# A change to a kernel

A Trainium2 kernel in Tile for eight cores. Each change is traced through the code before it is run; then its result is given, and at the end why.

## The inputs

From the reference program:

~~~python
D_MODEL = 1024
BATCH = 1
SEQ = 512
DEPTH = 2
CHUNK = 64
HEAD_DIM = 64
D_MIX = D_MODEL
FOX_HEADS = 4
FOX_W = FOX_HEADS * HEAD_DIM
QUERY_BLOCK = 128
S5_CH = 256
S5_GROUP = 16
S5_GROUPS = S5_CH // S5_GROUP
S5_STATE = 64
S5_LAM_RE_MAX = -1e-4
RET_HEADS = 4
RET_W = RET_HEADS * HEAD_DIM
SWA_HEADS = 4
SWA_KV_HEADS = 2
SWA_Q_W = SWA_HEADS * HEAD_DIM
SWA_KV_W = SWA_KV_HEADS * HEAD_DIM
SWA_WINDOW = 128
SWA_WIN_CHUNKS = SWA_WINDOW // CHUNK
ROPE_THETA = 10000.0
D_FF = 2816
PLE_DIM = 256
RMS_EPS = 1e-6
IN_SPLITS = (FOX_W, FOX_W, FOX_W, FOX_HEADS, S5_CH, RET_W, RET_W, RET_W, RET_W, SWA_Q_W, SWA_KV_W, SWA_KV_W)
D_IN = 3 * FOX_W + FOX_HEADS + S5_CH + 4 * RET_W + SWA_Q_W + 2 * SWA_KV_W
kernel_name = "hybrid_parallel_heads_streaming_encoder"
~~~

The reference program's inputs, by name, type and shape, before any split over the cores:

~~~text
x: bfloat16 [1, 512, 1024]
p: bfloat16 [2, 1, 512, 256]
norm_ff1: bfloat16 [2, 1024]
w1_ff1: bfloat16 [2, 1024, 2816]
w3_ff1: bfloat16 [2, 1024, 2816]
w2_ff1: bfloat16 [2, 2816, 1024]
norm_mix: bfloat16 [2, 1024]
w_in: bfloat16 [2, 1024, 2564]
fox_b_f: bfloat16 [2, 4]
fox_q_gain: bfloat16 [2, 64]
fox_k_gain: bfloat16 [2, 64]
s5_lam_re: bfloat16 [2, 16, 64]
s5_lam_im: bfloat16 [2, 16, 64]
s5_log_dt: bfloat16 [2, 16]
s5_b_re: bfloat16 [2, 16, 64, 16]
s5_b_im: bfloat16 [2, 16, 64, 16]
s5_c_re: bfloat16 [2, 16, 16, 64]
s5_c_im: bfloat16 [2, 16, 16, 64]
s5_d: bfloat16 [2, 256]
s5_w_glu: bfloat16 [2, 256, 256]
s5_b_glu: bfloat16 [2, 256]
swa_q_gain: bfloat16 [2, 64]
swa_k_gain: bfloat16 [2, 64]
swa_sinks: bfloat16 [2, 4]
w_out: bfloat16 [2, 1024, 1024]
norm_ff2: bfloat16 [2, 1024]
w1_ff2: bfloat16 [2, 1024, 2816]
w3_ff2: bfloat16 [2, 1024, 2816]
w2_ff2: bfloat16 [2, 2816, 1024]
norm_ple: bfloat16 [2, 1024]
w_ple_gate: bfloat16 [2, 1024, 1024]
w_ple_proj: bfloat16 [2, 256, 1024]
~~~

## The kernel

This version passes the check below. Parts that the changes do not touch are left out, as marked.

~~~python
import numpy as np
import ml_dtypes
from concourse import mybir
import concourse.bass as bass
BF = mybir.dt.bfloat16
F32 = mybir.dt.float32
F16 = mybir.dt.float16
AF = mybir.ActivationFunctionType
OP = mybir.AluOpType
AX = mybir.AxisListType
CORES = ("core_a", "core_b", "hbm")
GROUPS = [list(range(8))]
NEG = -1.0e30
EPS = 1e-6
FOX, RET, SWA, S5 = 0, 1, 2, 3
TYPE_ROW0 = {FOX: 0, S5: 256, RET: 512, SWA: 768}
def input_shard_spec():
    spec = {}
    for n in ("w1_ff1", "w3_ff1", "w1_ff2", "w3_ff2"):
        spec[n] = (None, None, CORES)
    for n in ("w2_ff1", "w2_ff2"):
        spec[n] = (None, CORES, None)
    for n in ("s5_lam_re", "s5_lam_im", "s5_log_dt", "s5_b_re", "s5_b_im", "s5_c_re", "s5_c_im", "s5_d"):
        spec[n] = (None, CORES)
    return spec
def _shared_consts():
# ... lines 27 to 32 left out
    for m in range(128):
        if m % 64 < 32:
            perm[m + 32, m] = -1.0
        else:
            perm[m - 32, m] = 1.0
    q = np.arange(128)[:, None]
    j = np.arange(128)[None, :]
    maskc = np.where(j <= q, 0.0, NEG)
    caus = np.where(q <= j, 1.0, 0.0)
    qc = np.arange(128)[:, None] // 64
    kc = (np.arange(256)[None, :] - 128) // 64
    maska = np.where((kc <= qc) & (kc >= qc - 1), 0.0, NEG)
    z = np.zeros((128, 4, 224))
# ... lines 46 to 50 left out
C_ID, C_ONES, C_BO, C_PERM, C_MASKC, C_CAUS, C_MASKA, C_Z = 0, 128, 256, 384, 512, 640, 768, 1024
C_LEN = 1024 + 896
def _rope_tab():
    inv = 1.0 / (10000.0 ** (np.arange(0, 64, 2, dtype=np.float64) / 64))
    ang = np.arange(512, dtype=np.float64)[None, :] * inv[:, None]
    return np.cos(ang), np.sin(ang)
def _rope12():
    c, s = _rope_tab()
    out = np.zeros((128, 2, 512))
    for o in (0, 32, 64, 96):
        out[o:o + 32, 0] = c
        out[o:o + 32, 1] = s
    return out.astype(np.float16)
def _rope_ret():
    c, s = _rope_tab()
    t = np.arange(512, dtype=np.float64)[None, :]
    res = np.zeros((4, 128, 2, 512))
    for h in range(4):
        lg = np.log1p(-np.exp2(-5.0 - h))
        for blk, f in ((0, np.exp(lg * t)), (64, np.exp(-lg * t) * 0.125)):
            for o in (0, 32):
                res[h, blk + o:blk + o + 32, 0] = c * f
                res[h, blk + o:blk + o + 32, 1] = s * f
    return res.astype(ml_dtypes.bfloat16)
def kernel(tc, ins, outs):
    nc = tc.nc
    out = outs[0]
    V, A, P, T = nc.vector, nc.scalar, nc.gpsimd, nc.tensor
    cst_d = nc.inline_tensor(_shared_consts(), name="cst_d")
    rope12_d = nc.inline_tensor(_rope12(), name="rope12_d")
    ropeR_d = nc.inline_tensor(_rope_ret(), name="ropeR_d")
    pid = nc.sync.partition_id()
    with (
        tc.sbuf_pool(name="per", bufs=1) as per,
        tc.sbuf_pool(name="wk", bufs=2) as wk,
        tc.sbuf_pool(name="sm", bufs=2) as sm,
        tc.psum_pool(name="psu", bufs=2) as psu,
        tc.psum_pool(name="psd", bufs=2) as psd,
        tc.psum_pool(name="psa", bufs=4) as psa,
    ):
        def pt(shape, dt, name):
            return per.tile(shape, dt, name=name)
        def bank(pool, name, dt=F32, n=512):
            t = pool.tile([128, n], dt, name=name, tag="bank")
            return t
        NOSYNC = mybir.DependencyInfo(mybir.DependencyClass.NoSync, mybir.DependencyReason.DATA)
        act_mark = [None]
        act_all = []
        def act(*args, **kw):
            i = A.activation(*args, **kw)
            if act_mark[0] is not None:
                tc.add_manual_dep(i.ins, act_mark[0].ins.name, NOSYNC, reason="act table order")
            act_all.append(i)
            return i
        def act_table(name):
            i = A.preload_act_table_set(name)
            for j in act_all:
                tc.add_manual_dep(i.ins, j.ins.name, NOSYNC, reason="act table order")
            act_all.clear()
            act_mark[0] = i
# ... lines 111 to 114 left out
        xt = wk.tile([64, 1024], BF, name="xt", tag="rs12", bufs=1)
        nc.sync.dma_start(
            out=xt[:], in_=ins["x"][0].rearrange("(a s) d -> a s d", a=2)[:, bass.ds(pid * 32, 32), :])
        ident = cst[:, C_ID:C_ID + 128]
# ... lines 119 to 123 left out
        maska = cst[:, C_MASKA:C_MASKA + 256]
        id16 = pt([128, 128], F16, "id16")
        V.tensor_copy(id16[:], ident)
        loads = []
        eng_i = [0]
        def wload(dst, src, gate=3):
            i = nc.sync.dma_start(out=dst, in_=src)
            if gate and len(loads) >= gate:
                tc.add_manual_dep(i.ins, loads[-gate].ins.name,
                                  mybir.DependencyInfo(mybir.DependencyClass.Sync, mybir.DependencyReason.DATA),
                                  reason="pace loads")
            loads.append(i)
            return i
        FW = {}
        def load_ffn(l, w, gate=3):
            n = "ff%d" % w
            w1 = wk.tile([128, 8, 352], BF, name="w1_%d_%d" % (l, w), tag="w1", bufs=2)
            w3 = wk.tile([128, 8, 352], BF, name="w3_%d_%d" % (l, w), tag="w3", bufs=2)
            w2 = wk.tile([128, 3, 1024], BF, name="w2_%d_%d" % (l, w), tag="w2", bufs=2)
# ... lines 143 to 152 left out
        MW = {}
        h_ = pid // 2
        kv_ = pid // 4
        def load_mix(l):
            wi = ins["w_in"][l].rearrange("(k p) f -> p k f", p=128)
            w12 = wk.tile([128, 8, 384], BF, name="w12_%d" % l, tag="w12", bufs=1)
            wv = wk.tile([128, 8, 130], BF, name="wv_%d" % l, tag="wv", bufs=1)
# ... lines 160 to 169 left out
            wg = wk.tile([128, 8, 256], BF, name="wg_%d" % l, tag="wg", bufs=1)
# ... lines 171 to 173 left out
        OW = {}
        def load_out(l):
            glu = wk.tile([128, 2, 256], BF, name="glu_%d" % l, tag="glu", bufs=1)
            wload(glu[:], ins["s5_w_glu"][l].rearrange("(k p) f -> p k f", p=128))
            wo = wk.tile([128, 8, 1024], BF, name="wo_%d" % l, tag="wo", bufs=1)
            so = ins["w_out"][l].rearrange("(k p) f -> p k f", p=128)
            for k in range(8):
                wload(wo[:, k], so[:, k])
            OW[l] = (glu, wo)
        PW = {}
        def load_ple(l):
            wpg = wk.tile([128, 8, 1024], BF, name="wpg_%d" % l, tag="wpg", bufs=1)
            so = ins["w_ple_gate"][l].rearrange("(k p) f -> p k f", p=128)
            for k in range(8):
                wload(wpg[:, k], so[:, k])
            wpp = wk.tile([128, 2, 1024], BF, name="wpp_%d" % l, tag="wpp", bufs=1)
            wload(wpp[:], ins["w_ple_proj"][l].rearrange("(k p) f -> p k f", p=128))
            PW[l] = (wpg, wpp)
        load_ffn(0, 1, gate=0)
        rows = pt([128, 128], BF, "rows")
        V.memset(rows[:], 0.0)
        for i, n in enumerate(("norm_mix", "norm_ff2", "norm_ple")):
            nc.sync.dma_start(out=rows[16 * i:16 * i + 16, :], in_=ins[n][:, :].rearrange("l (k p) -> (l k) p", p=128))
        for i, n in enumerate(("fox_q_gain", "fox_k_gain", "swa_q_gain", "swa_k_gain")):
            nc.sync.dma_start(out=rows[64 + 2 * (i // 2):66 + 2 * (i // 2), 64 * (i % 2):64 * (i % 2) + 64], in_=ins[n][:, :])
        nc.sync.dma_start(out=rows[72:76, 0:64], in_=ins["s5_lam_re"].rearrange("l g p -> (l g) p"))
        nc.sync.dma_start(out=rows[76:80, 0:64], in_=ins["s5_lam_im"].rearrange("l g p -> (l g) p"))
        ldt = pt([4, 1], BF, "ldt")
        nc.sync.dma_start(out=ldt[:], in_=ins["s5_log_dt"].rearrange("l (g o) -> (l g) o", o=1))
        nc.sync.dma_start(out=cst[:, 384:C_LEN], in_=cst_d[:, 384:C_LEN])
        nc.sync.dma_start(out=rows[68:72, :], in_=ins["s5_b_glu"][:, :].rearrange("l (k p) -> (l k) p", p=128))
        rope12 = pt([128, 2, 512], F16, "rope12")
        nc.sync.dma_start(out=rope12[:], in_=rope12_d[:, :, :])
        ropeR = pt([128, 2, 512], BF, "ropeR")
        nc.sync.dma_start(out=ropeR[:], in_=ropeR_d[bass.ds(h_, 1)].rearrange("o p a f -> (o p) a f"))
        sinkb = pt([128, 2], BF, "sinkb")
        bfb = pt([128, 2], BF, "bfb")
        for t_, n in ((sinkb, "swa_sinks"), (bfb, "fox_b_f")):
            for l in range(2):
                nc.sync.dma_start(out=t_[:, l:l + 1], in_=ins[n][l:l + 1, bass.ds(h_, 1)].to_broadcast([128, 1]))
        dcol = pt([128, 2], BF, "dcol")
        V.memset(dcol[:], 0.0)
        s5u = pt([128, 4, 16], BF, "s5u")
        s5w = pt([128, 4, 16], BF, "s5w")
        nc.sync.dma_start(out=s5u[0:64], in_=ins["s5_b_re"].rearrange("l g p c -> p (l g) c"))
        nc.sync.dma_start(out=s5u[64:128], in_=ins["s5_b_im"].rearrange("l g p c -> p (l g) c"))
        cn1 = pt([128, 2, 128], BF, "cn1")
        cn2 = pt([128, 2, 128], BF, "cn2")
        V.memset(cn1[:], 0.0)
        V.memset(cn2[:], 0.0)
        nc.sync.dma_start(out=cn1[96:128, :, 0:64], in_=ins["s5_c_re"].rearrange("l g c p -> (g c) l p"))
        nc.sync.dma_start(out=cn1[96:128, :, 64:128], in_=ins["s5_c_im"].rearrange("l g c p -> (g c) l p"))
        nc.sync.dma_start(out=dcol[96:128, :], in_=ins["s5_d"].rearrange("l c -> c l"))
        load_mix(0)
        load_out(0)
        load_ffn(0, 2)
        ptk = []
        for l in range(2):
            t = pt([64, 256], BF, "ptk%d" % l)
            nc.sync.dma_start(
                out=t[:], in_=ins["p"][l, 0].rearrange("(a s) d -> a s d", a=2)[:, bass.ds(pid * 32, 32), :])
            ptk.append(t)
# ... lines 236 to 247 left out
        H = [pt([128, 8, 32], F32, "hA"), pt([128, 8, 32], F32, "hB")]
        px = bank(psu, "px", BF, 1024)
        for k in range(8):
            T.transpose(px[:, k * 64:(k + 1) * 64], xt[:, k * 128:(k + 1) * 128], ident[0:64, 0:64])
        for a in range(2):
            V.tensor_copy(H[a][:], px[:, 0:512].rearrange("p (k a t) -> p a k t", k=8, a=2)[:, a])
        p1 = bank(psd, "prow1", BF, 1024)
        T.transpose(p1[:, 0:16], rows1[:], ident[0:16, 0:16])
        gf1 = pt([128, 16], F32, "gf1")
        V.tensor_copy(gf1[:], p1[:, 0:16])
        colf = pt([128, 128], F32, "colf")
        gcol = pt([128, 4], F32, "gcol")
        nbglu = pt([128, 4], F32, "nbglu")
        sinkf = pt([128, 2], F32, "sinkf")
        bff = pt([128, 2], F32, "bff")
        def small_params():
            V.tensor_copy(rows[96:100, :], ldt[:].to_broadcast([4, 128]))
            prow = bank(psa, "prow", BF, 1024)
            T.transpose(prow[:, 0:128], rows[:], ident)
            V.tensor_copy(colf[:], prow[:, 0:128])
            V.tensor_copy(colf[64:128, 72:80], colf[0:64, 72:80])
            V.tensor_copy(gcol[:], colf[:, 64:68])
            V.tensor_scalar_mul(gcol[0:64], colf[0:64, 64:68], 0.125)
            V.tensor_scalar_mul(nbglu[:], colf[:, 68:72], -1.0)
        def gain(which, l):
            if which == 0:
                return gf1[:, l * 8:l * 8 + 8]
            o = (which - 1) * 16 + l * 8
            return colf[:, o:o + 8]
        def exch(dst, src, rep=None, rea=None, stream=None):
            kw = dict(repeat=rep) if rep else dict(rearrange=rea)
            with tc.collective(replica_groups=GROUPS, shared_outs=[dst], sems=1, stream=stream) as cc:
                (recv,) = cc.sems
                inc = cc.remote_dma_broadcast_einops(dst, src, remote_sem=recv, **kw)
                cc.wait_inc(recv, inc, acquire=[dst])
        def norm(a, which, l, name):
            h = H[a]
            g = gain(which, l)
            sq = sm.tile([128, 8, 32], BF, name="sq", tag="sq")
            V.tensor_tensor(sq[:], h[:], h[:], op=OP.mult)
            ps = bank(psd, "pnorm")
            for k in range(8):
                T.matmul(ps[:, 0:32], lhsT=ones, rhs=sq[:, k, :], start=k == 0, stop=k == 7)
            hg = sm.tile([128, 8, 32], F32, name="hg", tag="hg")
            V.tensor_tensor(hg[:], h[:], g.unsqueeze(2).to_broadcast([128, 8, 32]), op=OP.mult)
            ln = sm.tile([128, 32], F32, name="ln", tag="ln%d" % a)
            act(ln[:], ps[:, 0:32], AF.Ln, bias=epsc[:])
            rs = sm.tile([128, 32], F32, name="rs", tag="rs%d" % a)
            act(rs[:], ln[:], AF.Exp, scale=-0.5)
            xn = sm.tile([128, 8, 32], F16, name="xn", tag="xn%d" % a)
            V.tensor_tensor(xn[:], hg[:], rs[:].unsqueeze(1).to_broadcast([128, 8, 32]), op=OP.mult)
            return xn
        def gather(a, xn):
            X = wk.tile([128, 8, 8, 32], F16, name="X", tag="X%d" % a, bufs=1)
            exch(X[:], xn[:], rep="R p k t -> S p R k t", stream=a)
            return X
        def sigmoid_r(dst, src, n, scale=-1.0, bias=None, tag="sg"):
            e = wk.tile([128, 512], F32, name="sge", tag="sge")
            if bias is None:
                act(e[:, 0:n], src, AF.Exp, scale=scale)
            else:
                for (o, m, b) in bias:
                    act(e[:, o:o + m], src[:, o:o + m], AF.Exp, scale=scale, bias=b)
            V.tensor_scalar(e[:, 0:n], e[:, 0:n], 1.0e18, 1.0, op0=OP.min, op1=OP.add)
            act(e[:, 0:n], e[:, 0:n], AF.Ln)
            act(dst, e[:, 0:n], AF.Exp, scale=-1.0)
        def ffn_up(a, l, w, X):
            w1, w3, w2 = FW[l, w]
            g = wk.tile([128, 3, 256], F16, name="g", tag="g%d" % a, bufs=1)
            for m in range(3):
                sz = 128 if m < 2 else 96
                ps = bank(psu, "pup")
                for i, ww in ((0, w1), (1, w3)):
                    for k in range(8):
                        T.matmul(ps[0:sz, i * 256:(i + 1) * 256], lhsT=ww[:, k, m * 128:m * 128 + sz],
                                 rhs=X[:, :, k, :], start=k == 0, stop=k == 7)
                r = wk.tile([128, 256], F32, name="sgr", tag="sgr")
                sigmoid_r_p(r[0:sz], ps[0:sz, 0:256], sz)
                V.tensor_tensor(r[0:sz], ps[0:sz, 0:256], r[0:sz], op=OP.mult)
                V.tensor_tensor(g[0:sz, m], ps[0:sz, 256:512], r[0:sz], op=OP.mult)
            return g
        def sigmoid_r_p(dst, src, sz):
            e = wk.tile([128, 256], F32, name="sge", tag="sgeP")
            act(e[0:sz], src, AF.Exp, scale=-1.0)
            V.tensor_scalar(e[0:sz], e[0:sz], 1.0e18, 1.0, op0=OP.min, op1=OP.add)
            act(e[0:sz], e[0:sz], AF.Ln)
            act(dst, e[0:sz], AF.Exp, scale=-1.0)
        def ffn_down(a, l, w, g):
            w1, w3, w2 = FW[l, w]
            src = wk.tile([128, 8, 8, 32], F16, name="src", tag="src%d" % a, bufs=1)
            for mm in range(4):
                ps = bank(psd, "pdn")
                for i in range(2):
                    m = mm * 2 + i
                    for k in range(3):
                        sz = 128 if k < 2 else 96
                        T.matmul(ps[:, i * 256:(i + 1) * 256], lhsT=w2[0:sz, k, m * 128:(m + 1) * 128],
                                 rhs=g[0:sz, k, :], start=k == 0, stop=k == 2)
                o = src[:, :, mm * 2:mm * 2 + 2, :].rearrange("p s m t -> p m s t")
                i_ = ps[:].rearrange("p (m s t) -> p m s t", m=2, s=8)
                if mm != 2:
                    act(o, i_, AF.Copy)
                else:
                    V.tensor_copy(o, i_)
            rcv = wk.tile([128, 8, 256], F16, name="rcv", tag="rcv%d" % a, bufs=1)
            exch(rcv[:], src[:].rearrange("p s m t -> p s (m t)"), rea="R p S f -> S p R f", stream=a)
            ps = bank(psd, "psum")
            for r in range(8):
                T.matmul(ps[:, 0:256], lhsT=id16[:], rhs=rcv[:, r, :], start=r == 0, stop=r == 7)
            h = H[a][:].rearrange("p k t -> p (k t)")
            V.scalar_tensor_tensor(h, ps[:, 0:256], 0.5, h, op0=OP.mult, op1=OP.add)
        QF = [pt([66, 256], F16, "QF%d" % a) for a in range(2)]
        QA = [pt([64, 256], F16, "QA%d" % a) for a in range(2)]
        RQ = [pt([64, 256], BF, "RQ%d" % a) for a in range(2)]
        KF = pt([66, 512], F16, "KF")
        KA = pt([64, 512], F16, "KA")
        RK = pt([64, 512], BF, "RK")
        VV = pt([128, 4, 128], F16, "VV")
        c01 = pt([128, 1], F32, "c01")
        def mixer_init():
            for a in range(2):
                V.memset(QF[a][64:66, :], 64.0)
            V.memset(c01[:], 1.0 / 64)
            V.memset(c01[0:1], 0.0)
            V.tensor_copy(sinkf[:], sinkb[:])
            V.tensor_copy(bff[:], bfb[:])
        TAB = {}
        mag = pt([128, 4], F32, "mag")
        s5s = pt([128, 24, 4], F32, "s5s")
        BW, CW, DW = {}, {}, {}
        def s5_scalars():
            s = lambda i: s5s[:, i, :]
            lre, th, dt, k, r, ab = s(0), s(1), s(2), s(3), s(4), s(5)
            lim = colf[:, 76:80]
            act(dt, colf[:, 96:100], AF.Exp)
            V.tensor_scalar_min(lre, colf[:, 72:76], -1e-4)
            V.tensor_tensor(th, lim, dt, op=OP.mult)
            V.tensor_tensor(s(6), lre, dt, op=OP.mult)
            act(mag[:], s(6), AF.Exp)
            MG = 12582912.0
            V.tensor_scalar(k, th, float(1.0 / (2 * np.pi)), MG, op0=OP.mult, op1=OP.add)
            V.tensor_scalar_add(k, k, -MG)
            c1 = 6.28125
            c2 = float(2 * np.pi - 6.28125)
            V.scalar_tensor_tensor(r, k, -c1, th, op0=OP.mult, op1=OP.add)
            V.scalar_tensor_tensor(r, k, -c2, r, op0=OP.mult, op1=OP.add)
            V.tensor_scalar(ab, r, -1.0, None, op0=OP.mult)
            V.tensor_tensor(ab, ab, r, op=OP.max)
            sh, ch, c, sn = s(7), s(8), s(9), s(10)
            act_table("trig_and_small")
            act(sh, r, AF.Sin, scale=0.5)
            act(ch, ab, AF.Sin, scale=-0.5, bias=hpi[:])
            V.scalar_tensor_tensor(s(11), sh, -2.0, sh, op0=OP.mult, op1=OP.mult)
            V.tensor_scalar_add(c, s(11), 1.0)
            V.scalar_tensor_tensor(sn, sh, 2.0, ch, op0=OP.mult, op1=OP.mult)
            V.tensor_tensor(s(12), mag[:], s(11), op=OP.mult)
            V.scalar_tensor_tensor(s(12), mag[:], -1.0, s(12), op0=OP.add, op1=OP.add)
            V.tensor_tensor(s(13), mag[:], sn, op=OP.mult)
            V.tensor_tensor(s(14), lre, lre, op=OP.mult)
            V.tensor_tensor(s(15), lim, lim, op=OP.mult)
            V.tensor_tensor(s(14), s(14), s(15), op=OP.add)
            V.reciprocal(s(14), s(14))
            V.tensor_tensor(s(16), s(12), lre, op=OP.mult)
            V.tensor_tensor(s(17), s(13), lim, op=OP.mult)
            V.tensor_tensor(s(16), s(16), s(17), op=OP.add)
            V.tensor_tensor(s(16), s(16), s(14), op=OP.mult)
            V.tensor_tensor(s(17), s(13), lre, op=OP.mult)
            V.tensor_tensor(s(18), s(12), lim, op=OP.mult)
            V.tensor_tensor(s(17), s(17), s(18), op=OP.subtract)
            V.tensor_tensor(s(17), s(17), s(14), op=OP.mult)
            V.tensor_scalar_mul(s(18), s(16), -1.0)
            V.memset(s5s[0:64, 19, 0:1], -1.0)
            V.memset(s5s[64:128, 19, 0:1], 1.0)
            V.memset(s5s[0:64, 19, 1:2], 1.0)
            V.memset(s5s[64:128, 19, 1:2], -1.0)
        CT = pt([128, 4, 512], F16, "CT")
        ST = pt([128, 4, 512], F16, "ST")
        base = {}
        def s5_base():
            s = lambda i: s5s[:, i, :]
            c_, s_ = s(20), s(21)
            t1 = sm.tile([128, 4, 16], F32, name="tb1", tag="tb1", bufs=1)
            t2 = sm.tile([128, 4, 16], F32, name="tb2", tag="tb2", bufs=1)
            for nm, w in (("b", 16), ("a", 32)):
                C = pt([128, 4, w], F32, "tc_" + nm)
                S = pt([128, 4, w], F32, "ts_" + nm)
                base[nm] = (C, S)
                if nm == "b":
                    V.tensor_copy(c_, s(9))
                    V.tensor_copy(s_, s(10))
                V.memset(C[:, :, 0:1], 1.0)
                V.memset(S[:, :, 0:1], 0.0)
                n = 1
                while n < w:
                    cb = c_.unsqueeze(2).to_broadcast([128, 4, n])
                    sb = s_.unsqueeze(2).to_broadcast([128, 4, n])
                    V.tensor_tensor(t1[:, :, 0:n], C[:, :, 0:n], cb, op=OP.mult)
                    V.tensor_tensor(t2[:, :, 0:n], S[:, :, 0:n], sb, op=OP.mult)
                    V.tensor_tensor(C[:, :, n:2 * n], t1[:, :, 0:n], t2[:, :, 0:n], op=OP.subtract)
                    V.tensor_tensor(t1[:, :, 0:n], S[:, :, 0:n], cb, op=OP.mult)
                    V.tensor_tensor(t2[:, :, 0:n], C[:, :, 0:n], sb, op=OP.mult)
                    V.tensor_tensor(S[:, :, n:2 * n], t1[:, :, 0:n], t2[:, :, 0:n], op=OP.add)
                    V.tensor_tensor(s(22), c_, s_, op=OP.mult)
                    V.tensor_tensor(s(23), s_, s_, op=OP.mult)
                    V.tensor_tensor(c_, c_, c_, op=OP.mult)
                    V.tensor_tensor(c_, c_, s(23), op=OP.subtract)
                    V.tensor_scalar_mul(s_, s(22), 2.0)
                    n *= 2
        def s5_tables(l):
            for lg in (2 * l, 2 * l + 1):
                cb, sb = (x[:, lg, :].unsqueeze(1).to_broadcast([128, 32, 16]) for x in base["b"])
                ca, sa = (x[:, lg, :].unsqueeze(2).to_broadcast([128, 32, 16]) for x in base["a"])
                for out_, x0, y0, x1, y1, op in ((CT, ca, cb, sa, sb, OP.subtract), (ST, sa, cb, ca, sb, OP.add)):
                    t1 = wk.tile([128, 32, 16], F32, name="tt1", tag="rt1", bufs=1)
                    t2 = wk.tile([128, 32, 16], F32, name="tt2", tag="rt2", bufs=1)
                    V.tensor_tensor(t1[:], x0, y0, op=OP.mult)
                    V.tensor_tensor(t2[:], x1, y1, op=OP.mult)
                    V.tensor_tensor(out_[:, lg, :].rearrange("p (a b) -> p a b", a=32), t1[:], t2[:], op=op)
        def s5_weights():
            sgn, nsgn = s5s[:, 19, 0:1], s5s[:, 19, 1:2]
            U, W = s5u, s5w
            V.tensor_copy(W[0:64], U[64:128])
            V.tensor_copy(W[64:128], U[0:64])
            V.tensor_scalar(W[:], W[:], sgn, None, op0=OP.mult)
            V.tensor_copy(cn2[96:128, :, 0:64], cn1[96:128, :, 64:128])
            V.tensor_copy(cn2[96:128, :, 64:128], cn1[96:128, :, 0:64])
            for l in range(2):
                for g in range(2):
                    lg = 2 * l + g
                    kre, kim, nkre = (s5s[:, i, lg:lg + 1] for i in (16, 17, 18))
                    for nm, (x0, c0, x1, c1) in (("b", (U, kre, W, kim)), ("s", (W, nkre, U, kim))):
                        tmp = wk.tile([128, 16], F32, name="btmp", tag="btmp")
                        pad = wk.tile([128, 128], BF, name="bpad", tag="bpad")
                        V.memset(pad[:], 0.0)
                        V.tensor_scalar(tmp[:], x0[:, lg], c0, None, op0=OP.mult)
                        V.scalar_tensor_tensor(pad[:, 96 + 16 * g:112 + 16 * g], x1[:, lg], c1, tmp[:], op0=OP.mult, op1=OP.add)
                        ps = bank(psa, "pbw", BF, 1024)
                        T.transpose(ps[:, 0:128], pad[:], ident)
                        w = pt([128, 128], BF, "BW%s_%d" % (nm, lg))
                        V.tensor_copy(w[:], ps[:, 0:128])
                        BW[nm, lg] = w
                ps = bank(psa, "pcw", BF, 1024)
                T.transpose(ps[:, 0:128], cn1[:, l], ident)
                T.transpose(ps[:, 128:256], cn2[:, l], ident)
                for g in range(2):
                    lg = 2 * l + g
                    w1 = pt([128, 128], BF, "CW1_%d" % lg)
                    w2 = pt([128, 128], BF, "CW2_%d" % lg)
                    V.memset(w1[:], 0.0)
                    V.memset(w2[:], 0.0)
                    o = 96 + 16 * g
                    V.tensor_scalar(w1[:, o:o + 16], ps[:, o:o + 16], nsgn, None, op0=OP.mult)
                    V.tensor_scalar_mul(w2[:, o:o + 16], ps[:, 128 + o:128 + o + 16], -1.0)
                    CW[lg] = (w1, w2)
                df = pt([128, 1], F32, "df%d" % l)
                V.tensor_copy(df[:], dcol[:, l:l + 1])
                dw = pt([128, 128], BF, "DW%d" % l)
                V.tensor_scalar(dw[:], ident, df[:], None, op0=OP.mult)
                DW[l] = dw
        s5carry = {}
        def mix_stage(a, l, X):
# ... lines 509 to 523 left out
            fa = sm.tile([2, 256], F32, name="fa", tag="fa", bufs=1)
            fm = sm.tile([2, 256], F32, name="fm", tag="fm", bufs=1)
# ... lines 526 to 531 left out
            G = sm.tile([2, 256], F32, name="G", tag="G")
            init = 0.0 if a == 0 else s5carry[l, "f"][:, 255:256]
            V.tensor_tensor_scan(G[:], onec[0:2].to_broadcast([2, 256]), fa[:], init, op0=OP.mult, op1=OP.subtract)
            s5carry[l, "f"] = G
            fh = sm.tile([2, 256], F16, name="fh", tag="fh", bufs=1)
            V.tensor_scalar(fh[:], G[:], c01[0:2], None, op0=OP.mult)
            V.scalar_tensor_tensor(KF[64:66, t0:t0 + 256], G[:], 1.0 / 64, fh[:], op0=OP.mult, op1=OP.subtract)
            sq = wk.tile([128, 512], F16, name="sq12", tag="sq12", bufs=1)
            act(sq[:], p12[:], AF.Square, scale=0.25)
            zb = wk.tile([128, 256], F16, name="zb", tag="zb")
            act(zb[:], p12[:, 256:512], AF.Copy, scale=gcol[:, 2 + l:3 + l])
            pn = bank(psa, "pn12")
            T.matmul(pn[:], lhsT=bo, rhs=sq[:], start=True, stop=True)
            rs = wk.tile([128, 512], F32, name="rs12", tag="rs12", bufs=1)
# ... lines 546 to 552 left out
            t1 = wk.tile([128, 256], F32, name="rt1", tag="rt1", bufs=1)
            t2 = wk.tile([128, 256], F32, name="rt2", tag="rt2", bufs=1)
# ... lines 555 to 559 left out
            vt = wk.tile([128, 256], F16, name="vt", tag="vt")
            act(vt[:], pv[:, 0:256], AF.Copy)
            pvt = bank(psa, "pvt", F16, 1024)
            for i in range(2):
                T.transpose(pvt[:, i * 128:(i + 1) * 128], vt[:, i * 128:(i + 1) * 128], id16[:])
            act(VV[:, 2 * a:2 * a + 2, :].rearrange("p a b -> p (a b)"), pvt[:, 0:256], AF.Copy)
            mo = wk.tile([128, 256], F16, name="mo", tag="mo%d" % a, bufs=1)
            tl = []
            for i in range(2):
                qi = 2 * a + i
                tl.append((i, 0, qi + 1, [((qi) * 128, maskc)]))
            attend(a, tl, QF[a], KF, None, mo, FOX)
            tl = []
            for i in range(2):
# ... lines 574 to 577 left out
            z3 = wk.tile([128, 256], BF, name="z3", tag="z3", bufs=1)
            act(z3[:], p3[:, 0:256], AF.Copy)
            pr3 = bank(psa, "pr3")
            T.matmul(pr3[:, 0:256], lhsT=perm, rhs=z3[:], start=True, stop=True)
            u1 = wk.tile([128, 256], BF, name="u1", tag="u1", bufs=1)
            u2 = wk.tile([128, 256], BF, name="u2", tag="u2", bufs=1)
# ... lines 584 to 588 left out
            prt = wk.tile([128, 4, 256], BF, name="prt", tag="prt", bufs=1)
            for J in range(nj):
                q0 = 128 if J == 2 * a + 1 else 0
                psr = bank(psa, "psr")
                T.matmul(psr[:, q0:256], lhsT=RK[:, J * 128:(J + 1) * 128], rhs=RQ[a][:, q0:256], start=True, stop=True)
                if J >= 2 * a:
                    V.tensor_tensor(prt[:, J, q0:q0 + 128], psr[:, q0:q0 + 128], caus, op=OP.mult)
                    if q0 == 0:
                        act(prt[:, J, 128:256], psr[:, 128:256], AF.Copy)
                else:
                    act(prt[:, J, :], psr[:, 0:256], AF.Copy)
            po = bank(psa, "por")
            for J in range(nj):
                q0 = 128 if J == 2 * a + 1 else 0
                T.matmul(po[:, q0:256], lhsT=VV[:, J, :], rhs=prt[:, J, q0:256], start=J == 0, stop=J == nj - 1)
            act(mo[32:64, :], po[32:64, 0:256], AF.Copy)
            parts = []
            for g in range(2):
                lg = 2 * l + g
                cs = CT[:, lg, t0:t0 + 256]
                sn = ST[:, lg, t0:t0 + 256]
                pb = bank(psa, "pb")
                T.matmul(pb[:, 0:256], lhsT=BW["b", lg][:], rhs=vt[:], start=True, stop=True)
                T.matmul(pb[:, 256:512], lhsT=BW["s", lg][:], rhs=vt[:], start=True, stop=True)
                w1 = wk.tile([128, 256], F32, name="w1s", tag="w1s")
                w2 = wk.tile([128, 256], F32, name="w2s", tag="w2s", bufs=1)
                V.tensor_tensor(w1[:], pb[:, 0:256], cs, op=OP.mult)
                V.tensor_tensor(w2[:], pb[:, 256:512], sn, op=OP.mult)
                V.tensor_tensor(w1[:], w1[:], w2[:], op=OP.add)
                wsc = wk.tile([128, 256], F32, name="wsc", tag="wsc%d" % g)
                init = 0.0 if a == 0 else s5carry[l, g][:, 255:256]
                V.tensor_tensor_scan(wsc[:], mag[:, lg:lg + 1].to_broadcast([128, 256]), w1[:], init, op0=OP.mult, op1=OP.add)
                s5carry[l, g] = wsc
                wc = wk.tile([128, 256], BF, name="wc", tag="wc%d" % g, bufs=1)
                ws = wk.tile([128, 256], BF, name="ws", tag="ws%d" % g, bufs=1)
                V.tensor_tensor(wc[:], wsc[:], cs, op=OP.mult)
                V.tensor_tensor(ws[:], wsc[:], sn, op=OP.mult)
                parts.append((wc, ws, CW[lg]))
            py = bank(psa, "py")
            T.matmul(py[:, 0:256], lhsT=DW[l][:], rhs=vt[:], start=True, stop=False)
            for g, (wc, ws, (c1, c2)) in enumerate(parts):
                T.matmul(py[:, 0:256], lhsT=c1[:], rhs=wc[:], start=False, stop=False)
                T.matmul(py[:, 0:256], lhsT=c2[:], rhs=ws[:], start=False, stop=g == 1)
            act(mo[96:128, :].bitcast(BF), py[96:128, 0:256], AF.Copy)
            rm = wk.tile([128, 8, 32], F16, name="rm", tag="rm%d" % a, bufs=1)
            exch(rm[:], mo[:].rearrange("p (s t) -> p s t", s=8), rea="R p S f -> S p R f", stream=a)
            return rm
        def attend(a, tl, Q, K, sink, mo, typ):
            tot = sum(n for _, _, n, _ in tl) * 128
            one = tot <= 512
            p = wk.tile([128, 896], F16, name="pp", tag="pp")
            l_ = sm.tile([128, 4], F32, name="l_", tag="l_")
            nm = sm.tile([128, 2], F32, name="nm", tag="nm")
            ps = bank(psa, "psc") if one else None
            o = 0
            offs = []
            for i, j0, n, masks in tl:
                nk = n * 128
                if one:
                    v = ps[:, o:o + nk]
                else:
                    ps = bank(psa, "psc")
                    v = ps[:, 0:nk]
                T.matmul(v, lhsT=Q[:, i * 128:(i + 1) * 128], rhs=K[:, j0 * 128:j0 * 128 + nk], start=True, stop=False)
                for m, (mo_, mk) in enumerate(masks):
                    T.matmul(v[:, mo_:], lhsT=ident, rhs=mk, start=False, stop=m == len(masks) - 1)
                c = nm[:, i:i + 1]
                if sink is None:
                    V.tensor_reduce(c, v, axis=AX.X, op=OP.max, negate=True)
                else:
                    V.tensor_reduce(c, v, axis=AX.X, op=OP.max)
                    V.tensor_scalar(c, c, sink, -1.0, op0=OP.max, op1=OP.mult)
                act(p[:, o:o + nk], v, AF.Exp, bias=c, accum_out=l_[:, i:i + 1])
                if sink is not None:
                    act(l_[:, 2 + i:3 + i], sink, AF.Exp, bias=c)
                offs.append(o)
                o += nk
            if sink is not None:
                V.tensor_tensor(l_[:, 0:2], l_[:, 0:2], l_[:, 2:4], op=OP.add)
            V.reciprocal(l_[:, 0:2], l_[:, 0:2])
            ptp = bank(psa, "ptp", F16, 1024)
            pT = wk.tile([128, 896], F16, name="pT", tag="pT")
            po = bank(psa, "po")
            for (i, j0, n, masks), o in zip(tl, offs):
                nk = n * 128
                V.tensor_scalar(p[:, o:o + nk], p[:, o:o + nk], l_[:, i:i + 1], None, op0=OP.mult)
                for m in range(n):
                    T.transpose(ptp[:, o + m * 128:o + (m + 1) * 128], p[:, o + m * 128:o + (m + 1) * 128], id16[:])
                if typ == FOX and i == 0:
                    V.tensor_copy(pT[:, o:o + nk], ptp[:, o:o + nk])
                else:
                    act(pT[:, o:o + nk], ptp[:, o:o + nk], AF.Copy)
                for m in range(n):
                    T.matmul(po[:, i * 128:(i + 1) * 128], lhsT=VV[:, j0 + m, :], rhs=pT[:, o + m * 128:o + (m + 1) * 128], start=m == 0, stop=m == n - 1)
            r0 = 32 * typ
            V.tensor_copy(mo[r0:r0 + 32, :], po[r0:r0 + 32, 0:256])
        def post_stage(a, l, rm, xn):
            glu, wo = OW[l]
            w12, wv, wg = MW[l]
            pk = bank(psa, "pk")
            for n, t in enumerate((FOX, S5, RET, SWA)):
                for q in range(2):
                    o = (n * 2 + q) * 32
                    for r in range(4):
                        x0 = C_Z + t * 224 + 96 - 32 * r
                        T.matmul(pk[:, o:o + 32], lhsT=cst[:, x0:x0 + 128], rhs=(rm[:, 4 * q + r, :].bitcast(BF) if t == S5 else rm[:, 4 * q + r, :]), start=r == 0, stop=r == 3)
            mb = wk.tile([128, 8, 32], F16, name="mb", tag="mb%d" % a, bufs=1)
            mb5 = wk.tile([128, 2, 32], BF, name="mb5", tag="mb5%d" % a, bufs=1)
            act(mb[:, 0:2].rearrange("p a b -> p (a b)"), pk[:, 0:64], AF.Copy)
            act(mb[:, 6:8].rearrange("p a b -> p (a b)"), pk[:, 192:256], AF.Copy)
            sr = wk.tile([128, 128], F32, name="sr", tag="sr%d" % a, bufs=1)
            V.tensor_copy(sr[:], pk[:, 64:192])
            x5 = sr[:, 0:64]
            yr = sr[:, 64:128]
            pg = bank(psa, "pg")
            for q in range(2):
                for k in range(8):
                    T.matmul(pg[:, q * 32:(q + 1) * 32], lhsT=wg[:, k, q * 128:(q + 1) * 128], rhs=xn[:, k, :], start=k == 0, stop=k == 7)
            sq = sm.tile([128, 64], BF, name="sqr", tag="sqr")
            V.tensor_tensor(sq[:], yr, yr, op=OP.mult)
            pn = bank(psa, "pnr")
            T.matmul(pn[:, 0:64], lhsT=bo, rhs=sq[:], start=True, stop=True)
            rr = sm.tile([128, 64], F32, name="rr", tag="rr")
            act(rr[:], pn[:, 0:64], AF.Ln, bias=epsc[:])
            act(rr[:], rr[:], AF.Exp, scale=-0.5)
            sg = sm.tile([128, 64], F32, name="sgm", tag="sgm")
            sigmoid_r(sg[:], pg[:, 0:64], 64)
            V.tensor_tensor(sg[:], pg[:, 0:64], sg[:], op=OP.mult)
            V.tensor_tensor(rr[:], rr[:], yr, op=OP.mult)
            V.tensor_tensor(mb[:, 4:6].rearrange("p a b -> p (a b)"), rr[:], sg[:], op=OP.mult)
            u = sm.tile([128, 64], F32, name="gu", tag="gu")
            V.tensor_tensor(u[:], x5, x5, op=OP.mult)
            V.tensor_scalar(u[:], u[:], 0.044715, 1.0, op0=OP.mult, op1=OP.add)
            V.tensor_tensor(u[:], u[:], x5, op=OP.mult)
            gg = sm.tile([128, 64], F32, name="gg", tag="gg")
            sigmoid_r(gg[:], u[:], 64, scale=-2.0 * float(np.sqrt(2.0 / np.pi)))
            V.tensor_tensor(gg[:], gg[:], x5, op=OP.mult)
            gb = sm.tile([128, 2, 32], BF, name="gb", tag="gb")
            V.tensor_copy(gb[:].rearrange("p a b -> p (a b)"), gg[:])
            pl = bank(psa, "pl")
            for m in range(2):
                for k in range(2):
                    T.matmul(pl[:, m * 32:(m + 1) * 32], lhsT=glu[:, k, m * 128:(m + 1) * 128], rhs=gb[:, k, :], start=k == 0, stop=k == 1)
            sl = sm.tile([128, 64], F32, name="sl", tag="sl")
            sigmoid_r(sl[:], pl[:, 0:64], 64, bias=[(0, 32, nbglu[:, 2 * l:2 * l + 1]), (32, 32, nbglu[:, 2 * l + 1:2 * l + 2])])
            V.tensor_tensor(mb5[:].rearrange("p a b -> p (a b)"), gg[:], sl[:], op=OP.mult)
            pw = bank(psd, "pw")
            for m in range(8):
                for n, k in enumerate((0, 1, 6, 7, 4, 5, 2, 3)):
                    T.matmul(pw[:, m * 32:(m + 1) * 32], lhsT=wo[:, k, m * 128:(m + 1) * 128], rhs=(mb5[:, k - 2, :] if k in (2, 3) else mb[:, k, :]), start=n == 0, stop=n == 7)
            h = H[a][:].rearrange("p k t -> p (k t)")
            V.tensor_tensor(h, h, pw[:, 0:256], op=OP.add)
        PP = {}
        def ple_proj(l):
            wpg, wpp = PW[l]
            pp_ = bank(psa, "ptp2", BF, 1024)
            for k in range(2):
                T.transpose(pp_[:, k * 64:(k + 1) * 64], ptk[l][:, k * 128:(k + 1) * 128], ident[0:64, 0:64])
            pT = sm.tile([128, 128], BF, name="ppT", tag="ppT")
            act(pT[:], pp_[:, 0:128], AF.Copy)
            po = bank(psa, "ppo")
            for m in range(8):
                for k in range(2):
                    T.matmul(po[:, m * 64:(m + 1) * 64], lhsT=wpp[:, k, m * 128:(m + 1) * 128], rhs=pT[:, k * 64:(k + 1) * 64], start=k == 0, stop=k == 1)
            pj = wk.tile([128, 8, 64], F32, name="pj%d" % l, tag="pj", bufs=1)
            act(pj[:].rearrange("p a b -> p (a b)"), po[:], AF.Copy)
            PP[l] = pj
        def ple_stage(a, l, xn):
            wpg, wpp = PW[l]
            pg = bank(psd, "ppg")
            for m in range(8):
                for k in range(8):
                    T.matmul(pg[:, m * 32:(m + 1) * 32], lhsT=wpg[:, k, m * 128:(m + 1) * 128], rhs=xn[:, k, :], start=k == 0, stop=k == 7)
            s = wk.tile([128, 256], F32, name="pls", tag="pls", bufs=1)
            sigmoid_r(s[:], pg[:, 0:256], 256)
            s3 = s[:].rearrange("p (k t) -> p k t", k=8)
            V.tensor_tensor(s3, s3, PP[l][:, :, a * 32:(a + 1) * 32], op=OP.mult)
            V.tensor_tensor(H[a][:], H[a][:], s3, op=OP.add)
        def final(a):
            hb = sm.tile([128, 8, 32], BF, name="hb", tag="hb%d" % a)
            V.tensor_copy(hb[:], H[a][:])
            ps = bank(psu, "pfin", BF, 1024)
            for k in range(8):
                T.transpose(ps[0:32, k * 128:(k + 1) * 128], hb[:, k, :], ident)
            ot = wk.tile([32, 1024], BF, name="ot", tag="sge")
            act(ot[:, 0:512], ps[0:32, 0:512], AF.Copy)
            V.tensor_copy(ot[:, 512:1024], ps[0:32, 512:1024])
            oa = wk.tile([32, 8, 1024], BF, name="oa", tag=("wo", "wpg")[a], bufs=1)
            exch(oa[:], ot[:], rep="R p f -> S p R f", stream=a)
            (nc.sync if a == 0 else nc.scalar).dma_start(
                out=out[0, a * 256:(a + 1) * 256, :].rearrange("(r t) d -> t r d", t=32), in_=oa[:])
        act_table("natural_log_exp_and_others")
        X = [None, None]
        xs = [None, None]
        rms = [None, None]
        def seg_in(a, l, w):
            X[a] = gather(a, norm(a, 0 if w == 1 else 2, l, "f"))
        def seg_ffn(a, l, w):
            ffn_down(a, l, w, ffn_up(a, l, w, X[a]))
        def seg_mixin(a, l):
            xs[a] = norm(a, 1, l, "mx")
            X[a] = gather(a, xs[a])
        def seg_mix(a, l):
            rms[a] = mix_stage(a, l, X[a])
        def seg_post(a, l):
            post_stage(a, l, rms[a], xs[a])
        def seg_ple(a, l):
            ple_stage(a, l, norm(a, 3, l, "pl"))
        seg_in(0, 0, 1)
        seg_in(1, 0, 1)
        small_params()
        s5_scalars()
        act_table("natural_log_exp_and_others")
        mixer_init()
        s5_base()
        seg_ffn(0, 0, 1)
        s5_tables(0)
        s5_weights()
        seg_mixin(0, 0)
        seg_ffn(1, 0, 1)
        seg_mixin(1, 0)
        seg_mix(0, 0)
        seg_post(0, 0)
        seg_in(0, 0, 2)
        seg_mix(1, 0)
        ple_proj(0)
        seg_ffn(0, 0, 2)
        seg_post(1, 0)
        seg_in(1, 0, 2)
        seg_ple(0, 0)
        seg_in(0, 1, 1)
        s5_tables(1)
        seg_ffn(1, 0, 2)
        seg_ffn(0, 1, 1)
        seg_ple(1, 0)
        seg_in(1, 1, 1)
        seg_mixin(0, 1)
        seg_ffn(1, 1, 1)
        seg_mixin(1, 1)
        seg_mix(0, 1)
        seg_post(0, 1)
        seg_in(0, 1, 2)
        seg_mix(1, 1)
        ple_proj(1)
        seg_ffn(0, 1, 2)
        seg_post(1, 1)
        seg_in(1, 1, 2)
        seg_ple(0, 1)
        seg_ffn(1, 1, 2)
        seg_ple(1, 1)
        for a in range(2):
            final(a)
~~~

## The check

Each version is built for the chip and then run in the instruction-level simulator with its race detector on. The run must end, and the outputs must be finite and agree with the reference within bounds. A version can fail by a data race, a semaphore race, a deadlock, NaN or inf, wrong values, a read of memory that it has not written, or a refusal by the build. The simulator fills memory that was never written with NaN and refuses most reads of bytes that still belong to an earlier tile. Tile gives a tile its slot at its first write; tiles of one tag take their slots in the order in which the code first writes them, while other ready work may be reordered; a deadlock over slots is found when the kernel is built.

## Change 1, to the kernel above

~~~diff
--- before.py
+++ after.py
@@ -276,10 +276,9 @@
             return colf[:, o:o + 8]
         def exch(dst, src, rep=None, rea=None, stream=None):
             kw = dict(repeat=rep) if rep else dict(rearrange=rea)
-            with tc.collective(replica_groups=GROUPS, shared_outs=[dst], sems=1, stream=stream) as cc:
-                (recv,) = cc.sems
-                inc = cc.remote_dma_broadcast_einops(dst, src, remote_sem=recv, **kw)
-                cc.wait_inc(recv, inc, acquire=[dst])
+            recv = csems.pop(0)
+            inc = cc.remote_dma_broadcast_einops(dst, src, remote_sem=recv, **kw)
+            cc.wait_inc(recv, inc, acquire=[dst])
         def norm(a, which, l, name):
             h = H[a]
             g = gain(which, l)
@@ -298,7 +297,7 @@
             V.tensor_tensor(xn[:], hg[:], rs[:].unsqueeze(1).to_broadcast([128, 8, 32]), op=OP.mult)
             return xn
         def gather(a, xn):
-            X = wk.tile([128, 8, 8, 32], F16, name="X", tag="X%d" % a, bufs=1)
+            X = XB[a]
             exch(X[:], xn[:], rep="R p k t -> S p R k t", stream=a)
             return X
         def sigmoid_r(dst, src, n, scale=-1.0, bias=None, tag="sg"):
@@ -349,7 +348,7 @@
                     act(o, i_, AF.Copy)
                 else:
                     V.tensor_copy(o, i_)
-            rcv = wk.tile([128, 8, 256], F16, name="rcv", tag="rcv%d" % a, bufs=1)
+            rcv = RB[a]
             exch(rcv[:], src[:].rearrange("p s m t -> p s (m t)"), rea="R p S f -> S p R f", stream=a)
             ps = bank(psd, "psum")
             for r in range(8):
@@ -630,7 +629,7 @@
                 T.matmul(py[:, 0:256], lhsT=c1[:], rhs=wc[:], start=False, stop=False)
                 T.matmul(py[:, 0:256], lhsT=c2[:], rhs=ws[:], start=False, stop=g == 1)
             act(mo[96:128, :].bitcast(BF), py[96:128, 0:256], AF.Copy)
-            rm = wk.tile([128, 8, 32], F16, name="rm", tag="rm%d" % a, bufs=1)
+            rm = MB[a]
             exch(rm[:], mo[:].rearrange("p (s t) -> p s t", s=8), rea="R p S f -> S p R f", stream=a)
             return rm
         def attend(a, tl, Q, K, sink, mo, typ):
@@ -770,71 +769,83 @@
             ps = bank(psu, "pfin", BF, 1024)
             for k in range(8):
                 T.transpose(ps[0:32, k * 128:(k + 1) * 128], hb[:, k, :], ident)
-            ot = wk.tile([32, 1024], BF, name="ot", tag="sge")
-            act(ot[:, 0:512], ps[0:32, 0:512], AF.Copy)
-            V.tensor_copy(ot[:, 512:1024], ps[0:32, 512:1024])
-            oa = wk.tile([32, 8, 1024], BF, name="oa", tag=("wo", "wpg")[a], bufs=1)
-            exch(oa[:], ot[:], rep="R p f -> S p R f", stream=a)
-            (nc.sync if a == 0 else nc.scalar).dma_start(
-                out=out[0, a * 256:(a + 1) * 256, :].rearrange("(r t) d -> t r d", t=32), in_=oa[:])
-        act_table("natural_log_exp_and_others")
-        X = [None, None]
-        xs = [None, None]
-        rms = [None, None]
-        def seg_in(a, l, w):
-            X[a] = gather(a, norm(a, 0 if w == 1 else 2, l, "f"))
-        def seg_ffn(a, l, w):
-            ffn_down(a, l, w, ffn_up(a, l, w, X[a]))
-        def seg_mixin(a, l):
-            xs[a] = norm(a, 1, l, "mx")
-            X[a] = gather(a, xs[a])
-        def seg_mix(a, l):
-            rms[a] = mix_stage(a, l, X[a])
-        def seg_post(a, l):
-            post_stage(a, l, rms[a], xs[a])
-        def seg_ple(a, l):
-            ple_stage(a, l, norm(a, 3, l, "pl"))
-        seg_in(0, 0, 1)
-        seg_in(1, 0, 1)
-        small_params()
-        s5_scalars()
-        act_table("natural_log_exp_and_others")
-        mixer_init()
-        s5_base()
-        seg_ffn(0, 0, 1)
-        s5_tables(0)
-        s5_weights()
-        seg_mixin(0, 0)
-        seg_ffn(1, 0, 1)
-        seg_mixin(1, 0)
-        seg_mix(0, 0)
-        seg_post(0, 0)
-        seg_in(0, 0, 2)
-        seg_mix(1, 0)
-        ple_proj(0)
-        seg_ffn(0, 0, 2)
-        seg_post(1, 0)
-        seg_in(1, 0, 2)
-        seg_ple(0, 0)
-        seg_in(0, 1, 1)
-        s5_tables(1)
-        seg_ffn(1, 0, 2)
-        seg_ffn(0, 1, 1)
-        seg_ple(1, 0)
-        seg_in(1, 1, 1)
-        seg_mixin(0, 1)
-        seg_ffn(1, 1, 1)
-        seg_mixin(1, 1)
-        seg_mix(0, 1)
-        seg_post(0, 1)
-        seg_in(0, 1, 2)
-        seg_mix(1, 1)
-        ple_proj(1)
-        seg_ffn(0, 1, 2)
-        seg_post(1, 1)
-        seg_in(1, 1, 2)
-        seg_ple(0, 1)
-        seg_ffn(1, 1, 2)
-        seg_ple(1, 1)
-        for a in range(2):
-            final(a)
+            ot = wk.tile([128, 256], BF, name="ot", tag="sgeP")
+            for c in range(4):
+                if c % 2:
+                    V.tensor_copy(ot[32 * c:32 * c + 32, :], ps[0:32, c * 256:(c + 1) * 256])
+                else:
+                    act(ot[32 * c:32 * c + 32, :], ps[0:32, c * 256:(c + 1) * 256], AF.Copy)
+            oa = XB[a][:].rearrange("p r k t -> p r (k t)").bitcast(BF)
+            exch(oa, ot[:], rep="R p f -> S p R f", stream=a)
+            for c in range(4):
+                (nc.sync if c % 2 == 0 else nc.scalar).dma_start(
+                    out=out[0, a * 256:(a + 1) * 256, c * 256:(c + 1) * 256].rearrange("(r t) d -> t r d", t=32),
+                    in_=oa[32 * c:32 * c + 32])
+        XB = [pt([128, 8, 8, 32], F16, "XB%d" % a) for a in range(2)]
+        RB = [pt([128, 8, 256], F16, "RB%d" % a) for a in range(2)]
+        MB = [pt([128, 8, 32], F16, "MB%d" % a) for a in range(2)]
+        NX = 26
+        bufs_ = [t[:] for t in XB + RB + MB]
+        with tc.collective(replica_groups=GROUPS, shared_outs=bufs_, sems=NX) as cc:
+            csems = list(cc.sems)
+            act_table("natural_log_exp_and_others")
+            X = [None, None]
+            xs = [None, None]
+            rms = [None, None]
+            def seg_in(a, l, w):
+                X[a] = gather(a, norm(a, 0 if w == 1 else 2, l, "f"))
+            def seg_ffn(a, l, w):
+                ffn_down(a, l, w, ffn_up(a, l, w, X[a]))
+            def seg_mixin(a, l):
+                xs[a] = norm(a, 1, l, "mx")
+                X[a] = gather(a, xs[a])
+            def seg_mix(a, l):
+                rms[a] = mix_stage(a, l, X[a])
+            def seg_post(a, l):
+                post_stage(a, l, rms[a], xs[a])
+            def seg_ple(a, l):
+                ple_stage(a, l, norm(a, 3, l, "pl"))
+            seg_in(0, 0, 1)
+            seg_in(1, 0, 1)
+            small_params()
+            s5_scalars()
+            act_table("natural_log_exp_and_others")
+            mixer_init()
+            s5_base()
+            seg_ffn(0, 0, 1)
+            s5_tables(0)
+            s5_weights()
+            seg_mixin(0, 0)
+            seg_ffn(1, 0, 1)
+            seg_mixin(1, 0)
+            seg_mix(0, 0)
+            seg_post(0, 0)
+            seg_in(0, 0, 2)
+            seg_mix(1, 0)
+            ple_proj(0)
+            seg_ffn(0, 0, 2)
+            seg_post(1, 0)
+            seg_in(1, 0, 2)
+            seg_ple(0, 0)
+            seg_in(0, 1, 1)
+            s5_tables(1)
+            seg_ffn(1, 0, 2)
+            seg_ffn(0, 1, 1)
+            seg_ple(1, 0)
+            seg_in(1, 1, 1)
+            seg_mixin(0, 1)
+            seg_ffn(1, 1, 1)
+            seg_mixin(1, 1)
+            seg_mix(0, 1)
+            seg_post(0, 1)
+            seg_in(0, 1, 2)
+            seg_mix(1, 1)
+            ple_proj(1)
+            seg_ffn(0, 1, 2)
+            seg_post(1, 1)
+            seg_in(1, 1, 2)
+            seg_ple(0, 1)
+            seg_ffn(1, 1, 2)
+            seg_ple(1, 1)
+            for a in range(2):
+                final(a)
~~~

### Trace

1. The diff, in order.
 - `exch`: loses its own `tc.collective`; takes `csems.pop(0)` and an outer `cc`; `stream` is now unused.
 - `gather`, `ffn_down`, `mix_stage`: receive tiles `X`, `rcv`, `rm` (tags X, rcv, rm) become fixed `XB[a]`, `RB[a]`, `MB[a]`.
 - `final`: `ot` goes from [32,1024], tag `sge`, to [128,256], tag `sgeP`; `oa` becomes a BF view of `XB[a]`; four output DMAs replace one.
 - Driver: the same calls in the same order, inside one collective with 26 semaphores and six shared buffers.

2. Names. `exch` reads `cc` and `csems`, which it no longer assigns, so both are closure variables of `kernel`. They are bound at `as cc` and `csems = list(cc.sems)`, before `seg_in(0, 0, 1)`, the first caller. `XB`, `RB` and `MB` are bound before that too. No name is read before it is bound.

3. Semaphore count. Per half and layer: `seg_in` w=1 (1), its `seg_ffn` (1), `seg_mixin` (1), `seg_mix` (1), `seg_in` w=2 (1), its `seg_ffn` (1), giving 6. `seg_ple` sends nothing. Two layers give 12, `final` makes 13, and two halves make 26. `NX = 26`, so the last `pop(0)` in `final(1)` empties the list exactly. Each semaphore serves one exchange and is waited on once, so a later exchange's increments cannot meet an earlier wait. 26 plus the 27 that Tile uses stay below the 256 on the core (the Trainium skill, overview), of which some are reserved.

4. Space. Per partition, `XB` is 8*8*32*2 = 4096 B, `RB` is 8*256*2 = 4096 B, `MB` is 512 B, each twice. The removed tags X, rcv and rm with `bufs=1` were the same sizes. Removing `oa` does not shrink tags wo and wpg, sized 16384 B by the weights. `ot` needs 512 B in slots of 1024 B (`[128, 256]` F32). Net growth is nil.

5. The main question: every exchange used to open a collective of its own on its destination, and that opening is gone for all but the start. May a fast peer overwrite this core's `XB[0]` for exchange n+1 while this core's PE still reads exchange n? First trip: exchange 1 fills `XB[0]` and `ffn_up` reads it in `rhs=X[:, :, k, :]` for m=0..2, both weights, k=0..7. Each product goes into `g`; `ffn_down` uses all of `g` in every `src` block; the send of `src` follows the last copy into it. A peer writes `XB[0]` again only in `seg_mixin(0, 0)`, whose `xn` comes from `H[0]`, which comes from `RB[0]` after `cc.wait_inc`. That receive pattern, `R p S f -> S p R f`, carries a slice from each of the eight cores, this one included. The peer's next write therefore follows this core's `src` send, which follows all its `XB[0]` reads. Ordered.

6. Middle trip: the mixer's `X`. Its readers are partly left out, but the printed products p12, pv and p3 feed the Q/K paths, `vt` and `z3`, and the results reach `mo`. `mo` is sent to every core into `MB[a]`, and the next `XB[a]` send, in `seg_in(a, l, 2)`, needs `post_stage` to update `H[a]` from `MB[a]` of all eight cores. The printed `post_stage` uses `xn`, the local tile, rather than `X` for the gate, so no `X` read there escapes the chain. Any read in unseen lines that fed nothing would escape it; none is visible.

7. `RB[a]`: eight identity matmuls read `rcv[:, r, :]` and the vector instruction adds their sum to `H[a]`. The next `RB[a]` writes come from a peer's `ffn_down`, which needs that peer's `X` from all cores, and this core's contribution to that `X` depends on the updated `H[a]`. With `seg_ple` in between the dependency still runs through `H[a]`. `MB[a]`: layer 0 reads in `pk` go through `mb`/`sr` to `H[a]`; layer 1 writes come after several all-core exchanges. Both close by data dependence through an all-to-all, not by queue order.

8. Could halves cross? `XB`, `RB` and `MB` are indexed by `a`, and each half has its own chain through `H[a]`. Half 1 running ahead touches no half 0 receive buffer. The shared KF, KA, RK and VV are local and unchanged.

9. Source reuse: may `src0` be overwritten while its send still reads? The next write of `src0` comes from an `ffn_up` that waited for all peers' `X`, and they waited for the slices of this `src`. `xn` and `mo` follow the same chain. A completed receive implies the data was read.

10. Hang? Each exchange sends and then waits, in the same program order on all cores; no send needs a later wait. Only one opening handshake is left, and its six buffers have no earlier users. No slot of another tag is held for it.

11. `final`, last trip a=1. `ps[0:32, c*256:(c+1)*256]` for c=0..3 is copied to `ot[32 * c:32 * c + 32, :]`; starts 0, 32, 64, 96 are quadrant starts, and both ScalarE and VectorE may read PSUM and write SBUF in bf16. Both read one bank, which the Trainium skill on PSUM calls a collision if simultaneous; Tile orders two engines within one PSUM tile. All 128 rows and 256 columns of `ot` are written before the send.

12. `oa` is [128,8,256] in BF, 2 bytes like F16, so the bitcast keeps 4096 B. `oa[32c+t, r, f]` holds token r*32+t, column c*256+f, and the output view `t r d` is [32,8,256] at column c*256: matching. Four chunks cover 1024 columns. The last `XB[a]` reads, layer 1 ff2, precede this core's `src`, which the peer needed for the `H[a]` it finalises. The output DMA follows `acquire=[oa]`, and nothing writes `XB[a]` afterwards.

13. Weighing. Semaphores, space, shapes and the final layout close by arithmetic. The riskiest new access is a peer's remote write into `XB[a]` without a fresh handshake. It closes through `exch(rcv[:], ...)` or `exch(rm[:], ...)`, waited on from all eight cores before `H[a]` allows the next send. What remains is how the builder treats a long collective whose buffers are acquired repeatedly, which no printed line decides. The forecast is a pass.

Verdict before the run: it passes the check (chance of passing: 72 in 100).

### Result

The version passed the check.

## Why change 1 passed

A near version failed with a data race:

~~~text
concourse.bass_interp.WorkerRaceCondition: Worker process crashed during simulation: 1 (exit code 1), 2 (exit code 1), 3 (exit code 1), 4 (exit code 1), 5 (exit code 1), 6 (exit code 1), 7 (exit code 1), 8 (exit code 1)
Worker 1 raised bass_rust.RaceCondition: Multi-core race on RB1_328: prior op issued by core 0, current op issued by core 6 (detected on core 0)
WRITE(RB1_328) without proper synchronization with prior op READ(RB1_328) which is core 0 PE instruction #3650, but this WRITE is only synchronized with core 0 PE instructions through #3636.
[cut]
~~~

From that version to this one:

~~~diff
--- before.py
+++ after.py
@@ -776,5 +776,5 @@
                 else:
                     act(ot[32 * c:32 * c + 32, :], ps[0:32, c * 256:(c + 1) * 256], AF.Copy)
-            oa = RB[a][:].bitcast(BF)
+            oa = XB[a][:].rearrange("p r k t -> p r (k t)").bitcast(BF)
             exch(oa, ot[:], rep="R p f -> S p R f", stream=a)
             for c in range(4):
~~~

The easiest place to break is the push in `final`: a peer writes this core's receive buffer, and the per-exchange opening that once covered the destination is gone. `cc.wait_inc` executes nothing here; it makes this core's later uses of the acquired buffer wait for the count. With no opening per exchange, reuse in this kernel must therefore be ordered by data: every read of the buffer has to come before something this core sends and the peer needs.

`oa = XB[a][:].rearrange("p r k t -> p r (k t)").bitcast(BF)` meets that. The last reads of `XB[a]` are the `rhs=X[:, :, k, :]` matmuls in `ffn_up`. They feed `g`, then `src`, and each peer needs a slice of that `src` before its `H[a]` is ready for `final`.

The near version used `oa = RB[a][:].bitcast(BF)`. The last `RB[a]` reads are the matmuls `rhs=rcv[:, r, :]`. After the last of them this core sends nothing more of that half until `final`, because `seg_ple` has no exchange. Core 6 can finish its own `H[1]` and push while core 0 still reads. The message shows this: a write to `RB1_328` by core 6 against an unsynchronised read, PE instruction #3650 on core 0, with ordering only through #3636. The PE reads `RB[1]` nowhere else in the code, so that read is one of those `rcv` matmuls. The rule comes from the code and the meaning of `wait_inc`, confirmed by the message.

On a chip. No chip run of this version is shown, and a pass in the simulator leaves that open.

The trace in hindsight. The forecast was right, and step 12 decided it: the last `XB[a]` reads come before this core's `src`, which each peer needs. Step 5 set up the same argument, and step 7 traced the `RB[a]` reuse between layers correctly.

Step 10 is false in "Each exchange sends and then waits": `cc.wait_inc` executes nothing here, and it is later uses of the acquired buffer that wait.

The counts hold: 6 exchanges per half and layer, 13 per half, 26 in all; 4096, 4096 and 512 B per buffer; 16384 B for wo and wpg.

Step 6 rested partly on left-out lines of `mix_stage`. The result settles, for the simulator, that repeated acquires inside one long collective are accepted, the doubt left in step 13.

To carry over. When several exchanges share one collective and a fixed receive buffer, check for each push that all the receiver's earlier reads of that buffer feed something the receiver has since sent and the pusher has waited for; the last exchange needs its own check, since a stage without an exchange may stand before it.
